# A change to a kernel

A Trainium2 kernel in raw Bass for eight cores. Each change is traced through the code before it is run; then its result is given, and at the end why.

## The inputs

From the reference program:

~~~python
D_MODEL = 1024
BATCH = 8
SEQ = 2048
DEPTH = 2
N_MIXERS = 2
D_FF = 4 * D_MODEL
NORM_EPS = 1e-6
GLA_HEADS = 4
GLA_DK = D_MODEL // 2 // GLA_HEADS
GLA_DV = D_MODEL // GLA_HEADS
GLA_GATE_RANK = 16
GLA_TAU = 16.0
GLA_CHUNK = 64
GLA_IN = 2 * GLA_HEADS * GLA_DK + 2 * D_MODEL + GLA_GATE_RANK
DIFF_HEADS = 8
DIFF_DH = D_MODEL // DIFF_HEADS // 2
DIFF_DV = 2 * DIFF_DH
DIFF_IN = 3 * D_MODEL
ROPE_THETA = 500000.0
ROPE_DIM = DIFF_DH // 4
Q_BLOCK = 128
N_GLA = (DEPTH + 1) // 2
N_DIFF = DEPTH // 2
def setup_inputs(seed: int = 0) -> dict:
    key = jax.random.key(seed)
    ks = jax.random.split(key, 24)
    D = D_MODEL
    nrm = jax.random.normal
    x = nrm(ks[0], (BATCH, SEQ, D), jnp.float32)
    c = nrm(ks[1], (BATCH, D), jnp.float32)
    offsets = jax.random.randint(ks[2], (BATCH, 1), 0, 4096, dtype=jnp.int32)
    positions = (offsets + jnp.arange(SEQ, dtype=jnp.int32)[None, :]).astype(jnp.int32)
    return {
        "x": x,
        "c": c,
        "positions": positions,
        "ada_w": nrm(ks[3], (DEPTH, D, 6 * D), jnp.float32) * (0.5 * D ** -0.5),
        "ada_b": nrm(ks[4], (DEPTH, 6 * D), jnp.float32) * 0.02,
        "norm_g": 1.0 + 0.05 * nrm(ks[5], (DEPTH, 2, D), jnp.float32),
        "mlp_w1": nrm(ks[6], (DEPTH, D, D_FF), jnp.float32) * D ** -0.5,
        "mlp_w2": nrm(ks[7], (DEPTH, D_FF, D), jnp.float32) * D_FF ** -0.5,
        "gla_w_in": nrm(ks[8], (N_GLA, D, GLA_IN), jnp.float32) * D ** -0.5,
        "gla_w_a2": nrm(ks[9], (N_GLA, GLA_GATE_RANK, GLA_HEADS * GLA_DK), jnp.float32) * GLA_GATE_RANK ** -0.5,
        "gla_b_a": 0.5 + 0.1 * nrm(ks[10], (N_GLA, GLA_HEADS * GLA_DK), jnp.float32),
        "gla_b_r": 0.02 * nrm(ks[11], (N_GLA, D), jnp.float32),
        "gla_norm_g": 1.0 + 0.05 * nrm(ks[12], (N_GLA, GLA_DV), jnp.float32),
        "gla_w_o": nrm(ks[13], (N_GLA, D, D), jnp.float32) * D ** -0.5,
        "diff_w_in": nrm(ks[14], (N_DIFF, D, DIFF_IN), jnp.float32) * D ** -0.5,
        "diff_lambda": 0.1 * nrm(ks[15], (N_DIFF, 4, DIFF_DH), jnp.float32),
        "diff_subln_g": 1.0 + 0.05 * nrm(ks[16], (N_DIFF, DIFF_DV), jnp.float32),
        "diff_w_o": nrm(ks[17], (N_DIFF, D, D), jnp.float32) * D ** -0.5,
        "final_g": 1.0 + 0.05 * nrm(ks[18], (D,), jnp.float32),
    }
~~~

## The kernel

This version passes the check below. Parts that the changes do not touch are left out, as marked.

~~~python
import contextlib
import math
import numpy as np
import concourse.bass as bass
import concourse.mybir as mybir
from concourse.bass_utils import run_bass_kernel_spmd
F32 = mybir.dt.float32
BF16 = mybir.dt.bfloat16
I32 = mybir.dt.int32
AF = mybir.ActivationFunctionType
ALU = mybir.AluOpType
AX = mybir.AxisListType
D = 1024
T = 2048
# ... lines 15 to 19 left out
def _block_order():
    order = [("ada", 0, 0), ("ada", 0, 1), ("glaA", 0), ("glaB", 0), ("ada", 0, 2), ("glaA", 1), ("glaB", 1)]
    order += [("ada", 0, n) for n in range(3, 6)]
    order += [("w1", 0, 0), ("w2", 0, 0), ("ada", 1, 0)]
    for g in range(1, 4):
        order += [("w1", 0, g), ("ada", 1, 2 * g - 1), ("w2", 0, g)]
        if g < 3:
            order.append(("ada", 1, 2 * g))
# ... lines 28 to 33 left out
BIDX = {b: i for i, b in enumerate(BLOCKS)}
# ... lines 35 to 51 left out
SEMS = [
    "cstb", "ones", "cact", "adaps", "modrow", "adaT", "modv", "dv",
    "sq", "psq", "ssq", "nln", "rstd", "tmp", "h", "xf",
    "wab", "aproj", "acopy", "aaug", "gz", "getmp", "gsp", "gv", "vtok", "gcum", "geb", "genb", "gr", "grg",
    "gq", "gqd", "gk", "gki", "gkt", "gktok", "gs", "gsT", "gp", "gst", "ges", "gSb", "go", "gsq", "gss",
# ... lines 57 to 72 left out
    def need(self, name, *key):
        return self.sem[name], (1 if self.known is None else self.known[(name,) + key])
# ... lines 75 to 79 left out
    free[b] = freed_by
def x_event(n, tb, k):
    return {1: ("xg", 1, tb, k), 2: ("xm", 0, 3, tb, k), 3: ("xa", 3, tb, k), 4: ("xm", 1, 3, tb, k)}[n]
SLOT = [0, 1, 0, 1, 3, 2, 0, 1, 1, 1] + [{"w1": 1, "w2": 2, "ada": 0}[b[0]] for b in BLOCKS[10:24]] + [1, 0, 1, 0] + [
# ... lines 84 to 86 left out
def w_free(i):
    b = BLOCKS[i]
    if b[0] == "ada":
        return ("adaps", b[1], b[2], 1)
    if b[0] == "glaA":
        return ("gk", 4 * b[1] + 3, 1)
# ... lines 93 to 105 left out
BLK_END = {(h, jq): s for s, (h, jq, kp) in enumerate(STEPS) if kp == jq}
BLK_AT = {s: hq for hq, s in BLK_END.items()}
BLK_SEQ = [BLK_AT[s] for s in sorted(BLK_AT)]
BLK_NO = {BLK_AT[s]: n for n, s in enumerate(sorted(BLK_AT))}
# ... lines 110 to 120 left out
def att_fill():
    fill = [([], []) for _ in range(NSTEP + 80)]
    for s in range(NSTEP):
        h, r = s // 36, s % 36
        if pair_at(s) is not None:
            fill[s + LAG_SS][0].append(("ss", pair_at(s)))
        if h == 7:
            continue
        if h % 2 == 0 and r % 4 < 2 and r < 32:
            fill[s][1].append(("pa", h + 1, r // 4, r % 4))
        if h % 2 and 7 <= r < 31:
            c, t = (r - 7) // 3, (r - 7) % 3
            if t < 2:
                fill[s][1].append(("pa", h + 1, c, t))
            if t != 1:
                fill[s][t // 2].append(("v", h // 2 + 1, 2 * c + t // 2))
    need = {0: (0, 1), 1: (2, 3), 2: (2, 3), 3: (0, 1)}
    queue = []
    for p in range(4):
        for j in (0, 3, 1, 2):
            at = max(BLK_END[(2 * p + 1, a)] for a in need[j]) + LAG_OUT
            queue += [(at, p, j, dch) for dch in range(8)]
    s = 0
    while queue:
        if s >= len(fill):
            fill += [([], []) for _ in range(16)]
        taken = any(item[0] in ("ss", "v") for part in fill[s] for item in part)
        both = s >= 36 * 7
        for part in range(2):
            if queue and queue[0][0] <= s and not taken and (part == 0 or both):
                fill[s][part].append(("o",) + queue.pop(0)[1:])
        s += 1
    while fill and not (fill[-1][0] or fill[-1][1]):
        fill.pop()
    return fill
FILL = att_fill()
HEAD_0 = [("pa", g) for g in range(3)] + [("v", t) for t in range(8)] + [("pa", g) for g in range(3, 8)] + [
    ("v", t) for t in range(8, 16)]
NALL = len(FILL) + 3
O_LAST = {p: max(s for s, parts in enumerate(FILL) for part in parts for item in part if item[:2] == ("o", p))
          for p in range(4)}
O_TAIL = [item[1:] for parts in FILL[NSTEP + 1:] for part in parts for item in part if item[0] == "o"]
O_BANK = {item[1:]: 7 for parts in FILL for part in parts for item in part if item[0] == "o"}
O_BANK.update({key: (0, 1, 2, 3, 6)[n % 5] for n, key in enumerate(O_TAIL)})
def fill_at(s):
    return FILL[s][0] + FILL[s][1] if 0 <= s < len(FILL) else []
def pa_bank(h, g):
# ... lines 168 to 203 stand in the diff
def ada_weights(B, l, nb_, k, half):
    if SLOT[BIDX[("ada", l, nb_)]] == 3:
        return B.hT[:, k, 1024 + half * 512:1536 + half * 512]
    return B.wsl[SLOT[BIDX[("ada", l, nb_)]]][:, k * 1024 + half * 512:k * 1024 + half * 512 + 512]
def pe_ada_rows(pe, T, B, free, l, nb_):
    pe.wait_ge(B.wsem[SLOT[BIDX[("ada", l, nb_)]]], B.wval(BIDX[("ada", l, nb_)]))
    pe.wait_ge(*T.need("cact"))
    pe.wait_ge(*T.need("ones"))
    for half in range(2):
        b = ada_bank(l, nb_, half)
        claim(pe, T, free, b, "modrow", l, nb_, half)
        for k in range(8):
            ins = pe.matmul(B.PS[b][0:1, :], B.cact[:, k:k + 1], ada_weights(B, l, nb_, k, half),
                            start=(k == 0), stop=(k == 7))
        ins.then_inc(*T.done("adaps", l, nb_, half))
def pe_ada_columns(pe, T, B, free, l, nb_):
    b = ada_bank(l, nb_, 2)
    claim(pe, T, free, b, "modv", l, nb_)
    pe.wait_ge(*T.need("modrow", l, nb_, 1))
    for m in range(8):
        ins = pe.matmul(B.PS[b][:, m:m + 1], B.modrow[0:1, m * 128:(m + 1) * 128], B.onesf[0:1, 0:1],
                        start=True, stop=True)
    ins.then_inc(*T.done("adaT", l, nb_))
def pe_ada(pe, T, B, free, l, nb_):
    pe_ada_rows(pe, T, B, free, l, nb_)
    pe_ada_columns(pe, T, B, free, l, nb_)
# ... lines 230 to 251 stand in the diff
def pe_norm_step(pe, T, B, free, n, tb, k):
    b = norm_bank(n, tb)
    if k == 0:
        claim(pe, T, free, b, "nln", n, tb)
    pe.wait_ge(*T.need(*sq_event(n, tb, k)))
    pe.matmul(B.PS[b], B.onesb[:], sq_buffer(B, n, k), start=(k == 0), stop=(k == 7)).then_inc(*T.done("ssq", n, tb, k))
def pe_norm(pe, T, B, free, n, tbs):
    pe.wait_ge(*T.need("ones"))
    for tb in tbs:
        for k in range(8):
            pe_norm_step(pe, T, B, free, n, tb, k)
def pe_mlp(pe, T, B, free, l):
    rot = 0
    for g in range(4):
        blk = BIDX[("w1", l, g)]
        w1 = B.wsl[SLOT[blk]]
        pe.wait_ge(B.wsem[SLOT[blk]], B.wval(blk))
        for tb in range(4):
# ... lines 270 to 285 left out
        for u in range(34):
            tb, dch = u // 8, u % 8
            if u < 32:
                b = rot % 4
                rot += 1
                claim(pe, T, free, b, "xm", l, g, tb, dch)
                for j in range(8):
                    if dch == 0:
                        pe.wait_ge(*T.need("hid", l, g, tb, j))
                    ins = pe.matmul(B.PS[b], w2[:, j * 1024 + dch * 128:j * 1024 + (dch + 1) * 128],
                                    B.hid[:, j, ts_(tb)], start=(j == 0), stop=(j == 7))
                ins.then_inc(*T.done("w2", l, g, tb, dch))
            if g == 3 and u >= 2:
                pe_norm_step(pe, T, B, free, 2 + 2 * l, (u - 2) // 8, (u - 2) % 8)
            if l == 0 and (g, u) in ADA_AT:
                pe_ada_rows(pe, T, B, free, 1, ADA_AT[g, u])
            if l == 0 and (g, u - 4) in ADA_AT:
                pe_ada_columns(pe, T, B, free, 1, ADA_AT[g, u - 4])
# ... lines 304 to 316 left out
    for hh in range(2):
# ... lines 318 to 323 left out
def pe_gla_transposes(pe, T, B, free, n):
    b = GLA_BANK["gkt", n]
# ... lines 326 to 328 left out
        for hh in range(2):
            ins = pe.transpose(out[:, (2 * c + hh) * 128:(2 * c + hh + 1) * 128], B.ki[:, hh, chunk(c)], B.identb)
    ins.then_inc(*T.done("gkt", n))
def pe_gla_aproj(pe, T, B, free, tb):
    b = GLA_BANK["aproj", tb]
# ... lines 334 to 340 left out
    ins.then_inc(*T.done("aproj", tb))
def pe_gla_gates(pe, T, B, free, m):
    g, tb = m // 4, m % 4
    if g == 0:
        pe.wait_ge(*T.need("acopy", tb))
    for c in range(4):
        b = GLA_BANK["gz", m, c // 2]
# ... lines 348 to 352 left out
        if c % 2:
            ins.then_inc(*T.done("gz", m, c // 2))
def pe_gla_out(pe, T, B, free, n, dchs):
    wB = gla_weights(B, n)[1]
    for dch in dchs:
        b = 4 + dch % 4
        claim(pe, T, free, b, "xg", n // 4, n % 4, dch)
        for j4 in range(4):
            if dch == 0:
                pe.wait_ge(*T.need("gog", n, j4))
            ins = pe.matmul(B.PS[b], wB[:, 4096 + j4 * 1024 + dch * 128:4096 + j4 * 1024 + (dch + 1) * 128],
                            B.rg[n % 2][:, j4, :], start=(j4 == 0), stop=(j4 == 3))
        ins.then_inc(*T.done("gw", n // 4, n % 4, dch))
# ... lines 366 to 371 left out
    for hh in range(2):
# ... lines 373 to 375 left out
def pe_gla_v(pe, T, B, free, m, c):
    wA = gla_weights(B, m)[0]
    b = GLA_BANK["gv", m, c]
# ... lines 379 to 383 left out
    ins.then_inc(*T.done("gv", m, c))
# ... lines 385 to 388 left out
def pe_gla_o(pe, T, B, free, n, c):
    for hh in range(2):
# ... lines 391 to 394 left out
        for jj in range(2):
            bo = 4 + hh * 2 + jj
            if c == 0:
                claim(pe, T, free, bo, "gt2", n, hh, jj)
            ins = pe.matmul(B.PS[bo][:, chunk(c)], B.vtok[n % 2][:, c, hh * 256 + jj * 128:hh * 256 + (jj + 1) * 128],
                            B.sTb[:, hh, chunk(c)], start=True, stop=gla_first(n, c))
            if not gla_first(n, c):
                ins = pe.matmul(B.PS[bo][:, chunk(c)], B.Sb[(c + 1) % 2][:, hh, jj * 128:(jj + 1) * 128],
# ... lines 403 to 405 left out
    for hh in range(2):
# ... lines 407 to 415 left out
    for k in range(8):
        ins = pe.matmul(B.PS[b], wt[:, k * width + col:k * width + col + 128], B.hT[:, k, ts_(m % 4)],
                        start=(k == 0), stop=(k == 7))
    ins.then_inc(*T.done(name, m, i))
def pe_gla_ss(pe, T, B, free, n, hh):
    b = GLA_BANK["gss", n, hh]
    claim(pe, T, free, b, "gln", n, hh)
    for jj in range(2):
        pe.wait_ge(*T.need("gsq", n, hh, jj))
        ins = pe.matmul(B.PS[b], B.onesb[:], B.sqb[jj], start=(jj == 0), stop=(jj == 1))
    ins.then_inc(*T.done("gss", n, hh))
def pe_gla(pe, T, B, free):
    for n in range(-1, 9):
        m = n + 1
        now, then = 0 <= n < 8, m < 8
        if now:
            pe_gla_scores(pe, T, B, free, n)
# ... lines 433 to 438 stand in the diff
            pe_gla_out(pe, T, B, free, n - 1, range(4, 6))
        if then:
# ... lines 441 to 448 stand in the diff
            if now:
                pe_gla_state(pe, T, B, free, n, c)
            if then:
                pe_gla_v(pe, T, B, free, m, c)
            if now:
# ... lines 454 to 461 stand in the diff
            if then:
                wA = gla_weights(B, m)[0]
                pe_gla_group(pe, T, B, free, "gq", "gqd", m, hh, wA, 1024, hh * 128)
                pe_gla_group(pe, T, B, free, "gk", "gki", m, hh, wA, 1024, 256 + hh * 128)
            if now:
                pe_gla_ss(pe, T, B, free, n, hh)
        if n == -1:
            pe_norm(pe, T, B, free, 0, (1,))
        if then:
            if m % 4 == 0:
# ... lines 472 to 477 stand in the diff
    col, tb, b = 256 * (g // 4) + 128 * (h % 2), g % 4, pa_bank(h, g)
    if half == 0:
        claim(pe, T, free, b, "at1", h, g)
        pe.wait_ge(B.wsem[SLOT[blk]], B.wval(blk))
    for k in range(4 * half, 4 * half + 4):
        if h == 0 and g < 4:
            pe.wait_ge(*T.need("h", 2, tb, k))
        ins = pe.matmul(B.PS[b], wt[:, k * 768 + col:k * 768 + col + 128], B.hT[:, k, ts_(tb)],
                        start=(k == 0), stop=(k == 7))
    if half == 1:
        ins.then_inc(*T.done("apa", h, g))
def pe_v_group(pe, T, B, free, p, tt):
    blk = BIDX[("att", p)]
    wt = B.wsl[SLOT[blk]]
    claim(pe, T, free, v_bank(p, tt), "avc", p, tt)
    pe.wait_ge(B.wsem[SLOT[blk]], B.wval(blk))
    for k in range(8):
# ... lines 495 to 545 left out
def pe_fill(pe, T, B, free, item):
# ... lines 547 to 555 left out
    else:
        p, j, dch = item[1:]
        wt = B.wsl[SLOT[BIDX[("att", p)]]]
        b = O_BANK[(p, j, dch)]
        claim(pe, T, free, b, "xa", p, j, dch)
        for hh in range(2):
            pe.wait_ge(*T.need("aoT", 4 * (2 * p + hh) + (1 if j in (0, 3) else 3)))
            ins = pe.matmul(B.PS[b], wt[:, 6144 + hh * 1024 + dch * 128:6144 + hh * 1024 + (dch + 1) * 128],
                            B.oT[:, hh, ts_(j)], start=(hh == 0), stop=(hh == 1))
        ins.then_inc(*T.done("ao", p, j, dch))
def pe_att(pe, T, B, free):
# ... lines 567 to 574 left out
            pe.wait_ge(*T.need(*free.pop(b)))
    pe_scores(pe, T, B, 0)
    pe_scores(pe, T, B, 1)
    for s in range(NALL):
        if s + 2 < NSTEP:
            pe_scores(pe, T, B, s + 2)
        if 1 <= s <= NSTEP:
            pe_sums(pe, T, B, s - 1)
        if s == NSTEP:
            for b in range(4):
                free[b] = ("ape", NSTEP - 1)
        for item in (FILL[s][0] if s < len(FILL) else []):
            pe_fill(pe, T, B, free, item)
        if s < NSTEP:
            pe_values(pe, T, B, s)
        for item in (FILL[s][1] if s < len(FILL) else []):
            pe_fill(pe, T, B, free, item)
    for b in (4, 5):
# ... lines 593 to 601 stand in the diff
    pe_att(pe, T, B, free)
    pe_norm(pe, T, B, free, 3, range(1))
    pe_mlp(pe, T, B, free, 1)
def act_ada(act, T, B, l, nb_):
    for half in range(2):
        act.wait_ge(*T.need("adaps", l, nb_, half))
        if nb_ > 0:
            act.wait_ge(*T.need("adaT", l, nb_ - 1))
# ... lines 610 to 616 stand in the diff
def act_rstd(act, T, B, n, tb):
    act.wait_ge(*T.need("ssq", n, tb, 7))
    if n == 0:
        if tb:
            act.wait_ge(*T.need("tmp", 0, tb - 1, 7))
    elif tb > 1:
        act.wait_ge(*(T.need("xf", tb - 2, 7) if n == 4 else T.need("tmp", n, tb - 2, 7)))
    elif n == 2:
        act.wait_ge(*T.need("rng", 3, 10))
    act.activation(rs_buffer(B, n, tb), B.PS[norm_bank(n, tb)], AF.Ln, bias=EPS, scale=1.0 / D).then_inc(*T.done("nln", n, tb))
    act.wait_ge(*T.need("nln", n, tb))
    act.activation(rs_buffer(B, n, tb), rs_buffer(B, n, tb), AF.Exp, scale=-0.5).then_inc(*T.done("rstd", n, tb))
def act_shift(act, T, B, n, tb, k):
    sh = B.modv[:, (n // 2) * 48 + (n % 2) * 24:(n // 2) * 48 + (n % 2) * 24 + 8]
    act.wait_ge(*T.need("tmp", n, tb, k))
    if n == 2 and tb == 0 and k == 0:
        act.wait_ge(*T.need("w1", 0, 3, 3, 7))
    if n == 0 and tb == 2 and k == 0:
# ... lines 635 to 637 left out
def act_norm(act, T, B, n, tbs):
# ... lines 639 to 642 left out
    for tb in tbs:
        for k in range(8):
            if sq_event(n, tb, k)[0] == "sq":
                act_square(act, T, B, n, tb, k)
# ... lines 647 to 650 left out
def act_mlp(act, T, B, l):
    for g in range(4):
        for tb in range(4):
# ... lines 654 to 668 left out
        if g == 3:
            for u in range(43):
                if u < 32:
                    act_square(act, T, B, 2 + 2 * l, u // 8, u % 8)
# ... lines 673 to 676 left out
        if l == 0 and g < 3:
            for u in range(32):
# ... lines 679 to 684 left out
                if (g, u) in ADA_AT:
                    act_ada(act, T, B, 1, ADA_AT[g, u])
def act_gla_gates(act, T, B, m):
    for half in range(2):
        act.wait_ge(*T.need("gz", m, half))
        if m > 0 and half == 0:
            act.wait_ge(*T.need("gcum", m - 1, 1))
        act.activation(B.spf[:, half * 512:half * 512 + 512], B.PS[GLA_BANK["gz", m, half]], AF.Exp,
                       scale=-1.0).then_inc(*T.done("getmp", m, half))
    for half in range(2):
        act.wait_ge(*T.need("getmp", m, half))
        act.activation(B.spf[:, half * 512:half * 512 + 512], B.spf[:, half * 512:half * 512 + 512], AF.Ln,
                       bias=1.0).then_inc(*T.done("gsp", m, half))
def act_gla_state(act, T, B, n, c):
    for hh in range(2):
# ... lines 700 to 704 left out
def act_gla_squares(act, T, B, n, hh):
    act.wait_ge(*T.need("go", n, 3))
    for jj in range(2):
        if hh:
            act.wait_ge(*T.need("gss", n, 0))
        elif n > 0:
            act.wait_ge(*T.need("gss", n - 1, 1))
        act.activation(B.sqb[jj], B.PS[4 + hh * 2 + jj], AF.Square).then_inc(*T.done("gsq", n, hh, jj))
def act_gla_root(act, T, B, n, hh):
    act.wait_ge(*T.need("gss", n, hh))
# ... lines 715 to 718 left out
    act.activation(B.grstd, B.PS[GLA_BANK["gss", n, hh]], AF.Ln, bias=EPS, scale=1.0 / 256).then_inc(
        *T.done("gln", n, hh))
    act.wait_ge(*T.need("gln", n, hh))
    act.activation(B.grstd, B.grstd, AF.Exp, scale=-0.5).then_inc(*T.done("grstd", n, hh))
# ... lines 723 to 728 left out
    if m > 0:
        act.wait_ge(*T.need("gki", m - 1, hh))
    act.activation(B.enb[:, hh, :], B.PS[2 + hh], AF.Exp, scale=-1.0).then_inc(*T.done("genb", m, hh))
def act_gla(act, T, B):
    for n in range(-1, 8):
        m = n + 1
        now, then = n >= 0, m < 8
        early = n in (0, 1)
        if now:
            act.wait_ge(*T.need("gkt", n))
            if n > 0:
                act.wait_ge(*T.need("gp", n - 1, 3))
            act.activation(B.ktok.rearrange("p c h f -> p (c h f)"), B.PS[GLA_BANK["gkt", n]].bitcast(BF16),
                           AF.Copy).then_inc(*T.done("gktok", n))
        if m < 4:
            act.wait_ge(*T.need("aproj", m))
            act.wait_ge(*T.need("aaug"))
            act.activation(B.a_aug[32:48, ts_(m)], B.PS[GLA_BANK["aproj", m]][32:48, :], AF.Copy).then_inc(
# ... lines 747 to 754 stand in the diff
            if then:
                act.wait_ge(*T.need("gv", m, c))
                if m >= 2:
                    act.wait_ge(*T.need("go", m - 2, c))
                act.activation(B.vtok[m % 2][:, c, :], B.PS[GLA_BANK["gv", m, c]], AF.Copy).then_inc(
                    *T.done("vtok", m, c))
            if c == 1 and early:
                act_rstd(act, T, B, 0, n + 2)
        if early:
            for k in range(4):
                act_shift(act, T, B, 0, n + 2, k)
        if now:
            act_gla_squares(act, T, B, n, 0)
        if then:
            act_gla_decays(act, T, B, m, 0)
            act_gla_decays(act, T, B, m, 1)
        if early:
            for k in range(4, 6):
                act_shift(act, T, B, 0, n + 2, k)
        if now:
            act_gla_squares(act, T, B, n, 1)
            act_gla_root(act, T, B, n, 0)
        if early:
            for k in range(6, 8):
                act_shift(act, T, B, 0, n + 2, k)
        if now:
            act_gla_root(act, T, B, n, 1)
        if n == -1:
            act_rstd(act, T, B, 0, 1)
        for jj in range(4):
            if then:
                act.wait_ge(*T.need("gr", m, jj))
                if m >= 2:
                    act.wait_ge(*T.need("gw", (m - 2) // 4, (m - 2) % 4, 7))
                bc = SM_BR + (m // 4) * 4 + jj
                act.activation(B.rg[m % 2][:, jj, :], B.PS[GLA_BANK["gr", m, jj]], AF.Silu,
                               bias=B.sm[:, bc:bc + 1]).then_inc(*T.done("grg", m, jj))
# ... lines 792 to 797 stand in the diff
def act_qn(act, T, B, h, g):
    act.wait_ge(*T.need("apa", h, g))
    if (h, g) != (0, 0):
        act.wait_ge(B.rotsem, 64 * (8 * h + g))
    act.activation(B.qn, B.PS[pa_bank(h, g)], AF.Copy).then_inc(*T.done("aqn", h, g))
def act_att(act, T, B):
    for g in range(8):
        act_qn(act, T, B, 0, g)
    for s in range(NALL):
        if s < NSTEP:
            h, jq, kp = STEPS[s]
            act.wait_ge(*T.need("as", s))
            if s >= 3:
                act.wait_ge(*T.need("asum", s - 3))
            if kp < jq:
                act.activation(B.pT[s % 3], B.Sset[:, s % 2], AF.Exp, scale=0.125).then_inc(*T.done("ape", s))
            else:
                act.activation(B.pT[s % 3][:, :, 0:256], B.Sset[:, s % 2, :, 0:256], AF.Exp, scale=0.125)
# ... lines 816 to 827 left out
            act.activation(B.c_rl[n % 2], B.c_rl[n % 2], AF.Exp, scale=-1.0).then_inc(*T.done("arl", n))
        n = pair_at(s - LAG_SQ)
        if n is not None:
            act.wait_ge(*T.need("ad", n, 1))
            if n >= 1:
                act.wait_ge(*T.need("ass", n - 1))
            act.activation(B.c_sq, B.c_d, AF.Square).then_inc(*T.done("asq", n))
        n = pair_at(s - LAG_LN)
        if n is not None:
            act.wait_ge(*T.need("ass", n))
            if n >= 1:
                act.wait_ge(*T.need("aoT", n - 1))
            act.activation(B.c_ln, B.PS[7], AF.Ln, bias=EPS, scale=1.0 / 128).then_inc(*T.done("aln", n))
        n = pair_at(s - LAG_RSTD)
        if n is not None:
            act.wait_ge(*T.need("aln", n))
            act.activation(B.c_ln, B.c_ln, AF.Exp, scale=-0.5).then_inc(*T.done("arstd", n))
# ... lines 845 to 853 stand in the diff
    act_norm(act, T, B, 1, range(1))
    act_mlp(act, T, B, 0)
    act_att(act, T, B)
    act_norm(act, T, B, 3, range(1))
    act_mlp(act, T, B, 1)
def dve_ada(dve, T, B, l, nb_):
    c0 = l * 48 + nb_ * 8
    dve.wait_ge(*T.need("adaT", l, nb_))
    dve.tensor_tensor(B.modv[:, c0:c0 + 8], B.PS[ada_bank(l, nb_, 2)][:, 0:8], B.sm[:, SM_AB + c0:SM_AB + c0 + 8],
                      ALU.add).then_inc(*T.done("modv", l, nb_))
def dve_scales(dve, T, B, l, halves):
    mo = l * 48
    dve.wait_ge(*T.need("modv", l, 1 + 3 * halves[-1]))
    if l:
        dve.wait_ge(*T.need("tmp", 1, 3, 7))
    for half in halves:
        dve.scalar_tensor_tensor(B.dv[:, half * 8:half * 8 + 8], B.modv[:, mo + 8 + 24 * half:mo + 16 + 24 * half], 1.0,
                                 B.sm[:, SM_NG + (2 * l + half) * 8:SM_NG + (2 * l + half) * 8 + 8],
                                 ALU.add, ALU.mult).then_inc(*T.done("dv", l, half))
def dve_scale_norm(dve, T, B, n, tb, k):
    if k == 0:
        dve.wait_ge(*T.need("rstd", n, tb))
    if n == 4:
# ... lines 877 to 883 stand in the diff
        dve.wait_ge(*T.need("h", n, tb - 1, k + 8 - ahead))
    else:
        dve.wait_ge(*T.need("dv", n // 2, n % 2))
        if n == 2:
            dve.wait_ge(*T.need("rope", 3, 1))
    if n == 0:
        dve.wait_ge(B.xsem[tb], 16)
    dve.scalar_tensor_tensor(tmp_buffer(B, n, k), B.xT[:, k, ts_(tb)], B.dv[:, (n % 2) * 8 + k:(n % 2) * 8 + k + 1],
                             rs_buffer(B, n, tb),
                             ALU.mult, ALU.mult).then_inc(*T.done("tmp", n, tb, k))
def dve_norm(dve, T, B, n, tbs):
    for tb in tbs:
        for k in range(8):
            dve_scale_norm(dve, T, B, n, tb, k)
def dve_mlp(dve, T, B, l):
    gate = B.modv[:, l * 48 + 40:l * 48 + 48]
    for g in range(4):
        for tb in range(4):
# ... lines 902 to 911 left out
        for u in range(43 if g == 3 else 32):
            tb, dch = u // 8, u % 8
            if u < 32:
                dve.wait_ge(*T.need("w2", l, g, tb, dch))
                if g > 0:
                    dve.wait_ge(*T.need("xm", l, g - 1, tb, dch))
                b = ((g * 8 + 4 + tb) * 8 + dch) % 4
                dve.scalar_tensor_tensor(B.xT[:, dch, ts_(tb)], B.PS[b], gate[:, dch:dch + 1],
                                         B.xT[:, dch, ts_(tb)], ALU.mult, ALU.add).then_inc(
                    *T.done("xm", l, g, tb, dch))
            if g == 3 and u >= 11:
                dve_scale_norm(dve, T, B, 2 + 2 * l, (u - 11) // 8, (u - 11) % 8)
            if l == 0:
# ... lines 925 to 927 left out
                if (g, u - 4) in ADA_AT:
                    dve_ada(dve, T, B, 1, ADA_AT[g, u - 4])
# ... lines 930 to 938 left out
    for hh in range(2):
# ... lines 940 to 950 left out
def dve_gla_gated(dve, T, B, n, hh):
    dve.wait_ge(*T.need("grstd", n, hh))
    for jj in range(2):
        if hh:
            dve.wait_ge(*T.need("gog", n, jj))
        elif n > 0:
            dve.wait_ge(*T.need("gog", n - 1, 2 + jj))
        dve.scalar_tensor_tensor(B.gt[jj], B.PS[4 + hh * 2 + jj], B.sm[:, SM_GNG + jj:SM_GNG + jj + 1], B.grstd,
                                 ALU.mult, ALU.mult).then_inc(*T.done("gt2", n, hh, jj))
    for jj in range(2):
        dve.wait_ge(*T.need("gt2", n, hh, jj))
        dve.wait_ge(*T.need("grg", n, hh * 2 + jj))
        dve.tensor_tensor(B.rg[n % 2][:, hh * 2 + jj, :], B.gt[jj], B.rg[n % 2][:, hh * 2 + jj, :], ALU.mult).then_inc(
            *T.done("gog", n, hh * 2 + jj))
def dve_gla(dve, T, B):
    gate = B.modv[:, 16:24]
    for n in range(-1, 9):
        m = n + 1
        now, then = 0 <= n < 8, m < 8
        early = n in (0, 1)
        if now:
            for hh in range(2):
                dve.wait_ge(*T.need("gs", n, hh))
                if n > 0:
                    dve.wait_ge(*T.need("go", n - 1, 3))
                dve.tensor_tensor(B.sTb[:, hh, :].rearrange("p (c f) -> p c f", c=4),
                                  B.PS[2 + hh].rearrange("p (c f) -> p c f", c=4),
                                  B.trib.unsqueeze(1).broadcast_to([128, 4, 128]), ALU.mult).then_inc(
                    *T.done("gsT", n, hh))
        if n >= 1:
            g, tb = (n - 1) // 4, (n - 1) % 4
            if n == 1:
                dve.wait_ge(*T.need("modv", 0, 2))
            for dch in range(8):
                dve.wait_ge(*T.need("gw", g, tb, dch))
                if g:
# ... lines 987 to 992 stand in the diff
            dve.tensor_copy(B.es, B.eb[:, :, 511:512].rearrange("p h o -> p (h o)")).then_inc(*T.done("ges", n))
# ... lines 994 to 1001 stand in the diff
                dve.wait_ge(*T.need("geb", m, hh))
                if now:
                    dve.wait_ge(*T.need("go", n, 3))
                dve.scalar_tensor_tensor(B.qd[:, hh, :], B.PS[GLA_BANK["gq", m, hh]], 128.0 ** -0.5, B.eb[:, hh, :],
                                         ALU.mult, ALU.mult).then_inc(*T.done("gqd", m, hh))
                dve.wait_ge(*T.need("gk", m, hh))
                dve.wait_ge(*T.need("genb", m, hh))
                if now:
                    dve.wait_ge(*T.need("gkt", n))
                dve.tensor_tensor(B.ki[:, hh, :], B.PS[GLA_BANK["gk", m, hh]], B.enb[:, hh, :], ALU.mult).then_inc(
                    *T.done("gki", m, hh))
            if early:
                for k in range(4 + 2 * hh, 6 + 2 * hh):
                    dve_scale_norm(dve, T, B, 0, n + 2, k)
        if now:
            for hh in range(2):
                dve_gla_gated(dve, T, B, n, hh)
# ... lines 1019 to 1022 left out
def dve_rope(dve, T, B, tb, step):
# ... lines 1024 to 1036 left out
    part = (m - 1) % 5
    if part == 0:
# ... lines 1039 to 1046 left out
    if part == 1:
        dve.tensor_copy(B.rki, B.rkf).then_inc(*T.done("rng", tb, m))
    elif part == 2:
        dve.tensor_copy(B.rkf, B.rki).then_inc(*T.done("rng", tb, m))
    elif part == 3:
# ... lines 1052 to 1078 left out
def dve_evictions(dve, T, B, gate, items):
    for item in items:
# ... lines 1081 to 1084 left out
        if item[0] == "o":
            p, j, dch = item[1:]
            dve.wait_ge(*T.need("ao", p, j, dch))
            dve.scalar_tensor_tensor(B.xT[:, dch, ts_(j)], B.PS[O_BANK[item[1:]]], gate[:, dch:dch + 1],
                                     B.xT[:, dch, ts_(j)], ALU.mult, ALU.add).then_inc(*T.done("xa", p, j, dch))
# ... lines 1090 to 1137 left out
def dve_program(dve, T, B):
# ... lines 1139 to 1154 left out
    for nb_ in range(2):
        dve_ada(dve, T, B, 0, nb_)
# ... lines 1157 to 1164 left out
def pool_weights(pool, T, B, first, last):
    for i in range(first, last):
        if W_BEFORE[i] is not None:
            pool.wait_ge(*T.need(*w_free(W_BEFORE[i])))
        if BLOCKS[i] == ("glaA", 1):
            pool.wait_ge(*T.need("h", 0, 3, 7))
        if SLOT[i] == 3:
            pool.dma_start(out=B.hT[:, :, 1024:2048], in_=B.wblk_d[i].rearrange("p (k c) -> p k c", k=8)).then_inc(
                B.wsem[3], 16)
        else:
            pool.dma_start(out=B.wsl[SLOT[i]], in_=B.wblk_d[i]).then_inc(B.wsem[SLOT[i]], 16)
def pool_rotate_sum(pool, T, B, h, g):
    pool.wait_ge(B.rotsem, 64 * (8 * h + g + 1))
    pool.tensor_tensor(B.t2, B.qp, B.S_[:, ts_(g % 4)], ALU.mult).then_inc(*T.done("at2", h, g))
    pool.wait_ge(*T.need("at2", h, g))
    pool.wait_ge(*T.need("at1", h, g))
    dst = (B.q_ if g < 4 else B.k_)[h % 2]
    if g % 4 == 0 and h >= 2:
        pool.wait_ge(*T.need("as", 36 * (h - 1) - 1))
    pool.tensor_tensor(dst[:, ts_(g % 4)], B.t1, B.t2, ALU.add).then_inc(*T.done("aqk", h, g))
# ... lines 1185 to 1191 stand in the diff
                pool.wait_ge(B.xsem[tb], 16)
            if sq_free(n, tb, k):
                pool.wait_ge(*T.need(*sq_free(n, tb, k)))
            elif n == 1:
                pool.wait_ge(*T.need("xg", 1, 3, 7))
            elif n == 3:
                pool.wait_ge(*T.need("xa", 3, 2, 7))
            pool.tensor_tensor(sq_buffer(B, n, k), B.xT[:, k, ts_(tb)], B.xT[:, k, ts_(tb)], ALU.mult).then_inc(
                *T.done("psq", n, tb, k))
# ... lines 1201 to 1209 stand in the diff
    pool_weights(pool, T, B, m0 + 3, a0 + 2)
    pool.wait_ge(*T.need("qpz"))
    for g in range(8):
        pool_rotate_sum(pool, T, B, 0, g)
    for s in range(2, NALL):
        for p in range(2):
            if s == O_LAST[p] + 2:
                pool_weights(pool, T, B, a0 + 2 + p, a0 + 3 + p)
        if s == O_LAST[2] + 2:
            pool_weights(pool, T, B, a0 + 4, a0 + 5)
        for item in fill_at(s - 3):
            if item[0] == "pa" and item[3] == 1:
                pool_rotate_sum(pool, T, B, item[1], item[2])
        if s - LAG_NRM in BLK_AT:
            n = BLK_NO[BLK_AT[s - LAG_NRM]]
            pool.wait_ge(B.rbsem[n % 2], 64 * (n // 2 + 1))
            pool.wait_ge(*T.need("acp", n))
# ... lines 1227 to 1229 left out
    pool_weights(pool, T, B, a0 + 5, a0 + 7)
    pool_squares(pool, T, B, 3)
    pool_weights(pool, T, B, a0 + 7, NBLK)
# ... lines 1233 to 1240 left out
def sp_att(sp, T, B):
    for g in range(8):
        sp_rotate(sp, T, B, 0, g)
    for s in range(NALL):
# ... lines 1245 to 1247 left out
        if s - 4 in BLK_AT:
# ... lines 1249 to 1252 left out
            for i in range(2):
                for half in range(2):
                    sp.dma_start(out=B.c_rb[n % 2][64 * half:64 * half + 64, i * 256:(i + 1) * 256],
                                 in_=B.c_rl[n % 2][64 * i:64 * i + 64, :]).then_inc(B.rbsem[n % 2], 16)
def sp_program(sp, T, B):
    sp.dma_start(out=B.sm[:], in_=B.sm_d).then_inc(B.smsem, 16)
    sp.dma_start(out=B.cstf[:], in_=B.cst_d).then_inc(B.cstsem, 16)
    sp.dma_start(out=B.xT[:, :, ts_(0)], in_=B.xv[:, :, ts_(0)]).then_inc(B.xsem[0], 16)
    sp.dma_start(out=B.waf, in_=B.wa_d).then_inc(B.wasem, 16)
    sp.dma_start(out=B.wa2f, in_=B.wa2_d).then_inc(B.wa2sem, 16)
    for tb, name in ((1, ("ada", 0, 1)), (2, ("glaB", 0)), (3, ("ada", 0, 2))):
        sp.wait_ge(B.wsem[SLOT[BIDX[name]]], B.wval(BIDX[name]))
        sp.dma_start(out=B.xT[:, :, ts_(tb)], in_=B.xv[:, :, ts_(tb)]).then_inc(B.xsem[tb], 16)
    sp.wait_ge(*T.need("h", 1, 3, 7))
    sp.dma_start(out=B.lrow, in_=B.rw_d).then_inc(B.rwsem, 16)
    for tb in range(4):
# ... lines 1269 to 1272 left out
    for tb in range(4):
# ... lines 1274 to 1277 left out
def program(known):
    nc = bass.Bass("TRN2", target_bir_lowering=False)
    B = Tiles()
    xT_d = nc.dram_tensor("xT", [D, T_], F32, kind="ExternalInput").ap()
    B.pos_d = nc.dram_tensor("pos", [1, T_], F32, kind="ExternalInput").ap()
    B.sm_d = nc.dram_tensor("sm", [128, NSM], F32, kind="ExternalInput").ap()
    B.rw_d = nc.dram_tensor("rw", [1, 256], F32, kind="ExternalInput").ap()
    B.wa_d = nc.dram_tensor("wa", [128, 8 * 48], F32, kind="ExternalInput").ap()
    B.wa2_d = nc.dram_tensor("wa2", [48, 512], F32, kind="ExternalInput").ap()
    B.cst_d = nc.dram_tensor("cst", [128, 512], F32, kind="ExternalInput").ap()
    B.wblk_d = nc.dram_tensor("wblk", [NBLK, 128, 8192], F32, kind="ExternalInput").ap()
    out_d = nc.dram_tensor("outT", [D, T_], F32, kind="ExternalOutput").ap()
    B.xv = xT_d.rearrange("(k p) t -> p k t", p=128)
    B.ov = out_d.rearrange("(k p) t -> p k t", p=128)
    with contextlib.ExitStack() as es:
        def sb(name, shape, dt):
            return es.enter_context(nc.sbuf_tensor(name, shape, dt))
        B.xT = sb("xTs", [128, 8, T_], F32)
        B.hT = sb("hTs", [128, 8, T_], BF16)
        wsl = [sb("wsl%d" % i, [128, 8192], BF16) for i in range(2)]
        B.trinegf = sb("trinegf", [128, 128], F32)[:]
        B.cstb = sb("cstb", [128, 512], BF16)
        B.onesb = sb("onesb", [128, 128], BF16)
        B.onesf = sb("onesf", [128, 128], F32)
        B.sm = sb("sms", [128, NSM], F32)
        B.modv = sb("modv", [128, 96], F32)
        B.dv = sb("dvs", [128, 64], F32)
        B.cact = sb("cact", [128, 8], BF16)
        B.lamv = sb("lamv", [128, 8], F32)
        U = sb("U", [128, UEND + 8192], BF16)
        B.wsl = [wsl[0][:], wsl[1][:], U[:, UEND:UEND + 8192]]
        ps = es.enter_context(nc.psum_tensor("ps", [128, 4096], F32))
        B.PS = [ps[:, i * 512:(i + 1) * 512] for i in range(8)]
        B.Sset = ps[:, 0:2048].rearrange("p (s i c) -> p s i c", s=2, i=2)
        B.wsem = [es.enter_context(nc.semaphore("d_w%d" % i)) for i in range(4)]
        B.xsem = [es.enter_context(nc.semaphore("d_x%d" % k)) for k in range(4)]
        B.smsem = es.enter_context(nc.semaphore("d_sm"))
        B.cstsem = es.enter_context(nc.semaphore("d_cst"))
        B.wasem = es.enter_context(nc.semaphore("d_wa"))
        B.wa2sem = es.enter_context(nc.semaphore("d_wa2"))
        B.rwsem = es.enter_context(nc.semaphore("d_rw"))
        B.rotsem = es.enter_context(nc.semaphore("d_rot"))
        B.rbsem = [es.enter_context(nc.semaphore("d_rb%d" % i)) for i in range(2)]
        B.possem = es.enter_context(nc.semaphore("d_pos"))
        B.outsem = es.enter_context(nc.semaphore("d_out"))
        B.wval = lambda i: 16 * W_COUNT[i]
        T = Tally(nc, es, known)
        B.identb = B.cstb[:, 0:128]
        B.trib = B.cstb[:, 128:256]
        B.permb = B.cstb[:, 384:512]
        B.negmb = B.cstb[:, 256:384]
        def Ub(off, n):
            return U[:, off:off + n]
        def Uf(off, n):
            return U[:, off:off + 2 * n].bitcast(F32)
        B.modrow = U[0:1, 28160:30208].bitcast(F32)
        B.sq = [Ub(NO + i * 512, 512) for i in range(2)]
        B.sq8 = [Ub(23552 + i * 512, 512) for i in range(8)]
        B.rs = [Uf(NO + 1024 + i * 1024, 512) for i in range(2)]
        B.tmp = [Uf(NO + 3072 + i * 1024, 512) for i in range(2)]
        B.hid = U[:, 0:16384].rearrange("p (j t) -> p j t", j=8)
        B.msq = [Uf(16384 + i * 1024, 512) for i in range(2)]
        o = 0
        B.rg = [U[:, o + i * 2048:o + (i + 1) * 2048].rearrange("p (j t) -> p j t", j=4) for i in range(2)]; o += 4096
        B.waf = Uf(o, 384)
        B.wa2f = U[0:48, o + 768:o + 1792].bitcast(F32)
        B.cstf = Uf(o + 1792, 512)
        B.gt = [Uf(o + i * 1024, 512) for i in range(2)]; o += 2048
        B.Tf = Uf(o, 512).rearrange("p (h f) -> p h f", h=2); o += 1024
        B.grstd = Uf(o, 512); o += 1024
        B.sqb = [Ub(o + i * 512, 512) for i in range(2)]; o += 1024
        B.eb = Uf(o, 1024).rearrange("p (h t) -> p h t", h=2); o += 2048
        B.qd = Ub(o, 1024).rearrange("p (h t) -> p h t", h=2); o += 1024
        B.ki = Ub(o, 1024).rearrange("p (h t) -> p h t", h=2); o += 1024
        B.ktok = Ub(o, 1024).rearrange("p (c h f) -> p c h f", c=4, h=2); o += 1024
        vt1 = Ub(o, 2048).rearrange("p (c f) -> p c f", c=4); o += 2048
        B.sTb = Ub(o, 1024).rearrange("p (h t) -> p h t", h=2); o += 1024
        B.Sb = [Ub(o + i * 512, 512).rearrange("p (h f) -> p h f", h=2) for i in range(2)]; o += 1024
        assert o == NO
        B.spf = Uf(o, 1024); o += 2048
        B.enb = Uf(o, 1024).rearrange("p (h t) -> p h t", h=2); o += 2048
        B.vtok = [Ub(o, 2048).rearrange("p (c f) -> p c f", c=4), vt1]; o += 2048
        B.a_aug = U[0:48, o:o + 2048]; o += 2048
        B.wab = Ub(o, 384); o += 384
        B.wa2b = U[0:48, o:o + 512]; o += 512
# ... lines 1363 to 1371 stand in the diff
        B.rkf = B.tmp[0]
        B.rki = B.tmp[1].bitcast(I32)
        B.q_ = [Ub(i * 2048, 2048) for i in range(2)]
        B.k_ = [Ub(4096 + i * 2048, 2048) for i in range(2)]
        B.v_ = [Ub(8192 + i * 4096, 4096).rearrange("p (t f) -> p t f", t=16) for i in range(2)]
        B.pT = [Ub(16384 + i * 1024, 1024).rearrange("p (i c) -> p i c", i=2) for i in range(3)]
        B.oT = Ub(19456, 4096).rearrange("p (h t) -> p h t", h=2)
        B.C_ = Ub(23552, 2048)
        B.S_ = Ub(25600, 2048)
        B.t1 = Uf(27648, 512)
        B.t2 = Uf(28672, 512)
        B.qn = Ub(29696, 512)
        assert 30208 <= UEND
        o = UEND
        B.c_o = [Uf(o + i * 1024, 512) for i in range(2)]; o += 2048
        B.c_rl = [Uf(o + i * 512, 256) for i in range(2)]; o += 1024
        B.c_rb = [Uf(o + i * 1024, 512) for i in range(2)]; o += 2048
        B.c_d = Uf(o, 512); o += 1024
        B.c_sq = Ub(o, 512); o += 512
        B.c_ln = Uf(o, 512); o += 1024
        B.qp = Ub(o, 512); o += 512
        assert o <= UEND + 8192
        B.lrow = U[0:1, 27648:28160].bitcast(F32)
        B.lsum = B.lamv[0:1, 2:8]
# ... lines 1396 to 1408 left out
def _prep_shared(inp):
# ... lines 1410 to 1418 left out
    for bi, name in enumerate(BLOCKS):
        kind = name[0]
        if kind == "ada":
            _, l, nb_ = name
            blocks[bi] = _kmaj(ada_w[l][:, nb_ * 1024:(nb_ + 1) * 1024])
# ... lines 1424 to 1482 left out
def kernel(x, c, positions, ada_w, ada_b, norm_g, mlp_w1, mlp_w2,
# ... lines 1484 to 1494 left out
    for b in range(NB):
        sm = sh["sm"].copy()
        sm[:, SM_C:SM_C + 8] = c[b].reshape(8, 128).T
        in_maps.append(dict(xT=np.ascontiguousarray(x[b].T), pos=np.ascontiguousarray(positions[b:b + 1]).view(np.float32),
# ... lines 1499 to 1505 left out
~~~

## The check

Each version is built for the chip and then run in the instruction-level simulator with its race detector on. The run must end, and the outputs must be finite and agree with the reference within bounds. A version can fail by a data race, a semaphore race, a deadlock, NaN or inf, wrong values, a read of memory that it has not written, or a refusal by the build. The simulator fills memory that was never written with NaN and refuses most reads of bytes that still belong to an earlier tile.

## Change 1, to the kernel above

~~~diff
--- before.py
+++ after.py
@@ -168,36 +168,51 @@
     return 6 if h else g % 2
 def v_bank(p, tt):
     return 7 if p else 2 + tt % 4
-GLA_ADA = {0: 2, 4: 3, 5: 4, 6: 5}
+GLA_ADA_ROWS = {4: 3, 5: 4, 6: 5}
+GLA_ADA_COLUMNS = {5: 3, 6: 4, 7: 5}
 def gla_banks():
-    users = [("ssq", 0)] + [("ada", nb_, part) for nb_ in range(2) for part in range(3)]
+    bank, turn = {}, 0
+    def users(*names):
+        nonlocal turn
+        for name in names:
+            bank[name] = turn
+            turn = 1 - turn
+    users(*[("ada", 0, part) for part in range(3)])
+    users(("ssq", 0))
+    users(*[("ada", 1, part) for part in range(3)])
     for n in range(-1, 8):
         m = n + 1
         if n >= 0:
-            users.append(("gkt", n))
+            users(("gkt", n))
+        if n in GLA_ADA_COLUMNS:
+            users(("ada", GLA_ADA_COLUMNS[n], 2))
         if m < 4:
-            users.append(("aproj", m))
+            users(("aproj", m))
         if m < 8:
-            users += [("gz", m, half) for half in range(2)]
-        if n in GLA_ADA:
-            users += [("ada", GLA_ADA[n], part) for part in range(2)]
+            users(("gz", m, 0), ("gz", m, 1))
+        if n == 0:
+            users(("ada", 2, 0), ("ada", 2, 1))
         for c in range(4):
             if m < 8:
-                users.append(("gv", m, c))
+                users(("gv", m, c))
             if c == 0 and n in (0, 1):
-                users.append(("ssq", n + 2))
-        if n in GLA_ADA:
-            users.append(("ada", GLA_ADA[n], 2))
+                users(("ssq", n + 2))
+        if n == 0:
+            users(("ada", 2, 2))
         for hh in range(2):
             if m < 8:
-                users += [("gq", m, hh), ("gk", m, hh)]
-            if n >= 0:
-                users.append(("gss", n, hh))
+                users(("gq", m, hh), ("gk", m, hh))
+            bank["gss", n, hh] = 2 + hh
         if n == -1:
-            users.append(("ssq", 1))
+            users(("ssq", 1))
         if m < 8:
-            users += [("gr", m, jj) for jj in range(4)]
-    return {user: i % 2 for i, user in enumerate(users)}
+            users(("gr", m, 0), ("gr", m, 1))
+            bank["gr", m, 2] = 2
+            users(("gr", m, 3))
+        if n in GLA_ADA_ROWS:
+            users(("ada", GLA_ADA_ROWS[n], 0))
+            bank["ada", GLA_ADA_ROWS[n], 1] = 3
+    return bank
 GLA_BANK = gla_banks()
 def ada_bank(l, nb_, part):
     return (4, 5, 4)[part] if l else GLA_BANK["ada", nb_, part]
@@ -230,22 +245,18 @@
 def norm_bank(n, tb):
     return tb % 2 + 6 if n else GLA_BANK["ssq", tb]
 def sq_event(n, tb, k):
-    return ("psq" if n == 0 or n in (1, 3) and (k % 2 or tb) else "sq", n, tb, k)
+    return ("psq" if n in (0, 1, 3) and (k % 2 or tb) else "sq", n, tb, k)
 def sq_buffer(B, n, k):
     if n == 0:
-        return B.sq4[k % 4]
+        return B.sq8a[k]
     return B.sq8[k] if n in (1, 3) else B.sq[k % 2]
 def rs_buffer(B, n, tb):
     return B.rs[tb % 2] if n else B.rs0
 def tmp_buffer(B, n, k):
-    return B.tmp[k % 2] if n else B.tmp4[k % 4]
+    return B.tmp[k % 2] if n else B.tmp3[k % 3]
 def sq_free(n, tb, k):
-    if n in (1, 3):
+    if n in (0, 1, 3):
         return ("ssq", n, tb - 1, k) if tb else None
-    if n == 0 and k >= 4:
-        return ("ssq", n, tb, k - 4)
-    if n == 0:
-        return ("ssq", n, tb - 1, k + 4) if tb else None
     if k >= 2:
         return ("ssq", n, tb, k - 2)
     return ("ssq", n, tb - 1, k + 6) if tb else None
@@ -433,6 +444,8 @@
             pe_gla_transposes(pe, T, B, free, n)
         if n >= 1:
             pe_gla_out(pe, T, B, free, n - 1, range(4))
+        if n in GLA_ADA_COLUMNS:
+            pe_ada_columns(pe, T, B, free, 0, GLA_ADA_COLUMNS[n])
         if m < 4:
             pe_gla_aproj(pe, T, B, free, m)
         if n >= 1:
@@ -441,8 +454,8 @@
             pe_gla_gates(pe, T, B, free, m)
         if n >= 1:
             pe_gla_out(pe, T, B, free, n - 1, range(6, 8))
-        if n in GLA_ADA:
-            pe_ada_rows(pe, T, B, free, 0, GLA_ADA[n])
+        if n == 0:
+            pe_ada_rows(pe, T, B, free, 0, 2)
         if then and m % 4 == 0:
             pe_gla_weights(pe, T, B, "glaA", m // 4)
         for c in range(4):
@@ -454,8 +467,8 @@
                 pe_gla_o(pe, T, B, free, n, c)
             if c == 0 and n in (0, 1):
                 pe_norm(pe, T, B, free, 0, (n + 2,))
-        if n in GLA_ADA:
-            pe_ada_columns(pe, T, B, free, 0, GLA_ADA[n])
+        if n == 0:
+            pe_ada_columns(pe, T, B, free, 0, 2)
         if then:
             pe_gla_decays(pe, T, B, free, m)
         for hh in range(2):
@@ -472,6 +485,8 @@
                 pe_gla_weights(pe, T, B, "glaB", m // 4)
             for jj in range(4):
                 pe_gla_group(pe, T, B, free, "gr", "grg", m, jj, gla_weights(B, m)[1], 512, jj * 128)
+        if n in GLA_ADA_ROWS:
+            pe_ada_rows(pe, T, B, free, 0, GLA_ADA_ROWS[n])
 def pe_qk_group(pe, T, B, free, h, g, half):
     blk = BIDX[("att", h // 2)]
     wt = B.wsl[SLOT[blk]]
@@ -593,9 +608,9 @@
         free[b] = ("acp", 63) if b == 4 else ("acl", 63)
 def pe_program(pe, T, B):
     free = {}
+    pe_ada(pe, T, B, free, 0, 0)
     pe_norm(pe, T, B, free, 0, range(1))
-    for nb_ in range(2):
-        pe_ada(pe, T, B, free, 0, nb_)
+    pe_ada(pe, T, B, free, 0, 1)
     pe_gla(pe, T, B, free)
     pe_norm(pe, T, B, free, 1, range(1))
     pe_mlp(pe, T, B, free, 0)
@@ -610,7 +625,10 @@
         act.activation(B.modrow[0:1, half * 512:half * 512 + 512], B.PS[ada_bank(l, nb_, half)][0:1, :], AF.Copy).then_inc(
             *T.done("modrow", l, nb_, half))
 def act_square(act, T, B, n, tb, k):
-    act.wait_ge(*T.need(*x_event(n, tb, k)))
+    if n == 0:
+        act.wait_ge(B.xsem[tb], 16)
+    else:
+        act.wait_ge(*T.need(*x_event(n, tb, k)))
     if sq_free(n, tb, k):
         act.wait_ge(*T.need(*sq_free(n, tb, k)))
     act.activation(sq_buffer(B, n, k), B.xT[:, k, ts_(tb)], AF.Square).then_inc(*T.done("sq", n, tb, k))
@@ -747,8 +765,8 @@
                 *T.done("acopy", m))
         if then:
             act_gla_gates(act, T, B, m)
-        if n in GLA_ADA:
-            act_ada(act, T, B, 0, GLA_ADA[n])
+        if n == 0:
+            act_ada(act, T, B, 0, 2)
         for c in range(4):
             if now:
                 act_gla_state(act, T, B, n, c)
@@ -792,6 +810,8 @@
             if n == -1:
                 act_shift(act, T, B, 0, 1, 2 * jj)
                 act_shift(act, T, B, 0, 1, 2 * jj + 1)
+        if n in GLA_ADA_ROWS:
+            act_ada(act, T, B, 0, GLA_ADA_ROWS[n])
 def act_rope(act, T, B, tb, which):
     act.wait_ge(*T.need("rng", tb, 1 + 5 * which + 4))
     act.activation((B.S_, B.C_)[which][:, ts_(tb)], B.rkf, AF.Sin).then_inc(*T.done("rope", tb, which))
@@ -845,9 +865,11 @@
 def act_program(act, T, B):
     act.wait_ge(B.smsem, 16)
     act.activation(B.cact[:], B.sm[:, SM_C:SM_C + 8], AF.Silu).then_inc(*T.done("cact"))
+    act_ada(act, T, B, 0, 0)
+    for k in range(0, 8, 2):
+        act_square(act, T, B, 0, 0, k)
     act_rstd(act, T, B, 0, 0)
-    for nb_ in range(2):
-        act_ada(act, T, B, 0, nb_)
+    act_ada(act, T, B, 0, 1)
     for k in range(8):
         act_shift(act, T, B, 0, 0, k)
     act_gla(act, T, B)
@@ -877,7 +899,7 @@
         dve.scalar_tensor_tensor(B.xT[:, k, ts_(tb)], B.xT[:, k, ts_(tb)], B.sm[:, SM_FG + k:SM_FG + k + 1], B.rs[tb % 2],
                                  ALU.mult, ALU.mult).then_inc(*T.done("xf", tb, k))
         return
-    ahead = 2 if n else 4
+    ahead = 2 if n else 3
     if k >= ahead:
         dve.wait_ge(*T.need("h", n, tb, k - ahead))
     elif tb > 0:
@@ -987,6 +1009,8 @@
                     dve.wait_ge(*T.need("xg", 0, tb, dch))
                 dve.scalar_tensor_tensor(B.xT[:, dch, ts_(tb)], B.PS[4 + dch % 4], gate[:, dch:dch + 1],
                                          B.xT[:, dch, ts_(tb)], ALU.mult, ALU.add).then_inc(*T.done("xg", g, tb, dch))
+        if n in GLA_ADA_COLUMNS:
+            dve_ada(dve, T, B, 0, GLA_ADA_COLUMNS[n])
         if now:
             for c in range(4):
                 dve_gla_state(dve, T, B, n, c)
@@ -994,8 +1018,8 @@
         if early:
             for k in range(4):
                 dve_scale_norm(dve, T, B, 0, n + 2, k)
-        if n in GLA_ADA:
-            dve_ada(dve, T, B, 0, GLA_ADA[n])
+        if n == 0:
+            dve_ada(dve, T, B, 0, 2)
         for hh in range(2):
             if then:
                 dve.wait_ge(*T.need("gq", m, hh))
@@ -1185,7 +1209,7 @@
     pool.wait_ge(*T.need("aqk", h, g))
 def pool_squares(pool, T, B, n, tbs=range(4)):
     for tb in tbs:
-        for k in range(1, 8, 2) if n and tb == 0 else range(8):
+        for k in range(8) if tb else range(1, 8, 2):
             if n:
                 pool.wait_ge(*T.need(*x_event(n, tb, k)))
             else:
@@ -1201,9 +1225,9 @@
 def pool_program(pool, T, B):
     a0 = BIDX[("att", 0)]
     m0 = BIDX[("w1", 0, 0)]
-    pool_weights(pool, T, B, 0, 2)
+    pool_weights(pool, T, B, 0, 3)
     pool_squares(pool, T, B, 0, range(1))
-    pool_weights(pool, T, B, 2, 5)
+    pool_weights(pool, T, B, 3, 5)
     pool_squares(pool, T, B, 0, range(1, 4))
     pool_weights(pool, T, B, 5, m0 + 3)
     pool_squares(pool, T, B, 1)
@@ -1363,9 +1387,9 @@
         B.es = Uf(o, 2); o += 4
         assert o <= 28160
         o = UEND
-        B.sq4 = [Ub(o + i * 512, 512) for i in range(4)]; o += 2048
+        B.sq8a = [Ub(o + i * 512, 512) for i in range(8)]; o += 4096
         B.rs0 = Uf(o, 512); o += 1024
-        B.tmp4 = [Uf(o + i * 1024, 512) for i in range(4)]; o += 4096
+        B.tmp3 = [Uf(o + i * 1024, 512) for i in range(3)]; o += 3072
         assert o <= UEND + 8192
         B.posb = B.rs[0].bitcast(I32)
         B.ang = B.rs[1]
~~~

### Trace

1. Hunks in order.
- `gla_banks`: banks 0/1 alternate by `turn`; `gss` goes to banks 2/3, `gr` jj 2 to bank 2, ada rows part 1 (nb 3 to 5) to bank 3. Rows now fall at n = 4, 5, 6 and columns at n = 5, 6, 7.
- `sq_event`, `sq_buffer`, `tmp_buffer`, `sq_free`: norm 0 uses `sq8a` and `tmp3`; its even k of tb 0 move to ScalarE.
- `pe_gla`: columns after `pe_gla_out(range(4))`, rows at the iteration's end, nb 2 still at n = 0.
- `pe_program`: ada 0 before norm tb 0.
- `act_square`, `act_gla`, `act_program`: xsem wait, moved `act_ada`, four squares before `act_rstd`.
- `dve_scale_norm`: `ahead` 4 becomes 3.
- `dve_gla`: `dve_ada` for columns after the `xg` loop.
- `pool_squares`, `pool_program`: odd k only for tb 0; three weight blocks first.
- Layout: `sq8a`, `rs0`, `tmp3` at UEND.

2. Layout. 4096 + 1024 + 3072 = 8192 elements, so `assert o <= UEND + 8192` holds with equality. The region is also weight slot 2, first loaded by block 5, `("glaA", 1)`, which waits for `T.need("h", 0, 3, 7)`. That last shift follows the last read of `tmp3`, and through it the last reads of `rs0` and `sq8a`. Closed.

3. Start-up. Does Pool's third block, glaA0 in slot 0, block the squares? If `W_BEFORE` names the slot's previous block, it waits for `("adaps", 0, 0, 1)`. PE now starts with `pe_ada(0, 0)`, which needs only weights, `cact` and `ones`, so no square is needed first. Banks run ada 0: 0, 1, 0; `ssq` 0: 1; ada 1: 0, 1, 0. `ssq` 0 waits for `modrow 0 0 1`, which ScalarE issues first. Ada 1 part 1 on bank 1 waits for `nln 0 0`, and `act_rstd(0, 0)` stands before `act_ada(0, 1)`. No cycle.

4. Squares. For tb 0, ScalarE writes k = 0, 2, 4, 6 after `act.wait_ge(B.xsem[tb], 16)`, and Pool writes 1, 3, 5, 7. PE waits on `sq` or `psq` by the same predicate. Pool at tb 1 writes buffer k after `("ssq", 0, 0, k)`, which follows the reading matmul. Every buffer is written before its read. Closed.

5. `tmp3`. With three buffers, k = 0 of the next tb reuses buffer 0, last read by shift k = 6. The wait is `T.need("h", n, tb - 1, k + 8 - ahead)`, which is h 5, one short; k = 1 waits for h 6 while buffer 1 was last read by shift 7. k = 2 waits for h 7 and needs only h 5. Is this a race?
DVE at k = 0 first waits for `rstd 0 tb`. ScalarE issues `act_rstd(0, 1)` after all tb 0 shifts, `act_rstd(0, 2)` at n = 0 after the tb 1 shifts of n = -1, and `act_rstd(0, 3)` at n = 1 after all tb 2 shifts of n = 0. The Trainium skill's PSUM page describes ScalarE's queue as strict FIFO and engine-attached updates as firing on completion. It does not state in-order completion for ScalarE in so many words, so the ordering is likely rather than stated outright. The kernel's untagged diagonal `Exp` into `pT`, having no increment of its own, also suggests that later ScalarE completions are relied on. A small possibility of a reported race remains.

6. New DVE waits inside early n. k = 3 now waits for h 0 of its own tb, which ScalarE issues after its c loop. DVE has already issued `dve_gla_state` for all four c, so that loop can finish. k = 7 waits for h 4, which ScalarE issues after both decays; PE's decays precede its gq and gk groups. No cycle is visible.

7. Banks 2 and 3. `gss(n, 0)` follows the decays of m on PE, and ScalarE does both decays before `act_gla_root(n, 0)`. `gr` jj 2 claims bank 2 behind `gln n 0`, and ScalarE does both roots before the `gr` reads. Rows at n = 4 put part 1 in bank 3 behind `gln 4 1`; `act_ada` frees it at the end of ScalarE's iteration 4. Nothing suspicious in the printed order.

8. Weight timing. ada 3, in slot 1, replaces glaB0, whose last use is `pe_gla_out(3, ...)` at n = 4, before the rows at the end of n = 4. Rows 4 at n = 5 need `adaT` 3, whose columns precede them in n = 5. `modrow` is not overwritten early, because `act_ada` waits for `adaT` of nb - 1.

9. Columns at n = 5, m = 6. The bank users in order are `("gkt", 5)` at turn t, `("ada", 3, 2)` at 1 - t, no `aproj` since m is 6, `("gz", 6, 0)` at t, `("gz", 6, 1)` at 1 - t. Thus the column product and the second gate half share one bank whatever t is.
PE order in that iteration:
- `pe_gla_out(pe, T, B, free, n - 1, range(4))`
- `pe_ada_columns(pe, T, B, free, 0, GLA_ADA_COLUMNS[n])`, where `claim(pe, T, free, b, "modv", l, nb_)` makes `modv 0 3` the release of the bank
- `pe_gla_out(..., range(4, 6))`
- `pe_gla_gates(pe, T, B, free, m)`
- `pe_gla_out(..., range(6, 8))`

10. When is `modv 0 3` produced? DVE's `dve_ada(dve, T, B, 0, GLA_ADA_COLUMNS[n])` stands after the whole `for dch in range(8)` loop. That loop waits `dve.wait_ge(*T.need("gw", g, tb, dch))`, with g = 1 and tb = 0, for dch 0 to 7. The increments for dch 6 and 7 come from `pe_gla_out(range(6, 8))`, behind the gates on PE.

11. Running it. PE issues gw 0 to 3, the columns, then gw 4 and 5; banks 4 and 5 are released by xg 0 and 1, which DVE supplies. DVE advances through xg 5 and stops on gw 6. PE enters the gates: c = 0 uses bank t, released by `gktok 5` from ScalarE, so c = 0 and 1 go through. At c = 2, `b = GLA_BANK["gz", m, c // 2]` is the columns' bank, and its claim waits for `modv 0 3`. DVE gives that only after gw 7, and PE gives gw 6 and 7 only after c = 2 and 3. PE waits on DVE and DVE waits on PE.

12. Can something break the cycle? The claim lines inside `pe_gla_gates` are left out, as is the top of `claim`, but `claim` ends in `free[b] = freed_by` and the gate bank is a rotating one that needs its previous reader finished. If no claim stood there, the gate matmul would overwrite the bank before DVE's read, also a failure. Both engines take these waits in program order, so no schedule helps. Iteration n = 6 has the same shape; n = 7 has no gates since m = 8. At n = 0, nb 2 does not suffer, because its `dve_ada` and columns stay after the c loop.

13. Weighing. Space, start-up, square buffers and banks 2/3 close. The `tmp3` wait is off by one, but the rstd wait probably covers it. The cycle `gz 6 1` → `modv 0 3` → `gw 1 0 6` → `gz 6 1` occurs on every schedule. The forecast is that PE and VectorE stop for ever in iteration n = 5 and the version fails by deadlock.

Verdict before the run: it deadlocks (chance of passing: 4 in 100).

### Result

The version deadlocked.

~~~text
DeadlockException: Deadlock detected!
simulate(): machine quiescent with 5 timeline(s) still parked — deadlock:
  Core 0: PE waits for DVE, DVE waits for PE.
  Core 0: PE is stuck at I-3614 (EventSemaphore, just before kernel.py:361): s_modv (Sem124) is 3 and must be >= 4. DVE I-20705 (TensorTensor, kernel.py:884) would add 1, but comes 7 instructions after I-20698, where DVE is stuck; 8 more instructions would add to it.
  Core 0: DVE is stuck at I-20698 (EventSemaphore, just before kernel.py:1010): s_gw (Sem167) is 38 and must be >= 39. PE I-3621 (Matmult, kernel.py:374) would add 1, but comes 7 instructions after I-3614, where PE is stuck; 25 more instructions would add to it.
  Core 0: ACT is stuck at I-16959 (EventSemaphore, just before kernel.py:710): s_gz (Sem138) is 13 and must be >= 14. PE I-3616 (Matmult, kernel.py:361) would add 1, but comes 2 instructions after I-3614, where PE is stuck; 2 more instructions would add to it.
  Core 0: SP is stuck at I-54 (EventSemaphore, just before kernel.py:1291): s_h (Sem132) is 32 and must be >= 64. ACT I-17210 (Activation, kernel.py:654) would add 1, but comes 251 instructions after I-16959, where ACT is stuck; 95 more instructions would add to it.
  Core 0: PL is stuck at I-989 (EventSemaphore, just before kernel.py:1199): s_adaps (Sem121) is 8 and must be >= 10. PE I-3837 (Matmult, kernel.py:231) would add 1, but comes 223 instructions after I-3614, where PE is stuck; 15 more instructions would add to it.
~~~

## Trying a fix

Step 11 found this cycle. PE at 361 is the second gate half's claim for s_modv 4, which is modv 0 3. DVE at 1010 waits for s_gw 39 (32 + 7, dch 6). `dve_ada` must precede the dch loop.

~~~diff
--- before.py
+++ after.py
@@ -1004,4 +1004,6 @@
             if n == 1:
                 dve.wait_ge(*T.need("modv", 0, 2))
+            if n in GLA_ADA_COLUMNS:
+                dve_ada(dve, T, B, 0, GLA_ADA_COLUMNS[n])
             for dch in range(8):
                 dve.wait_ge(*T.need("gw", g, tb, dch))
@@ -1010,6 +1012,4 @@
                 dve.scalar_tensor_tensor(B.xT[:, dch, ts_(tb)], B.PS[4 + dch % 4], gate[:, dch:dch + 1],
                                          B.xT[:, dch, ts_(tb)], ALU.mult, ALU.add).then_inc(*T.done("xg", g, tb, dch))
-        if n in GLA_ADA_COLUMNS:
-            dve_ada(dve, T, B, 0, GLA_ADA_COLUMNS[n])
         if now:
             for c in range(4):
~~~

At n = 5, 6 and 7 the columns follow only gw 0 to 3, which need VectorE results of the previous iteration, so adaT arrives before any xg of this one. VectorE then frees the bank before the gates claim it. The order of the modv counts stays. Remaining risks are the `tmp3` wait, which rests on ScalarE's order, and left-out uses of banks or modulation later on. Chance of passing: 82 in 100.

The patched version passed the check.

The run bears out that the cycle is gone at n = 5 and 6; n = 7 had none, since no gates follow its columns. The patched version was not run on a chip. It cures the fault and keeps the new schedule. In exchange, VectorE's evictions of n = 5, 6 and 7 now wait for the columns. The try's "`dve_ada` must precede the dch loop" is too strong: a place inside the loop, ahead of the wait for dch 6, would also break the cycle.

## Why change 1 failed

A bank's release has to be reachable on its engine without work that PE issues after that bank's next claim. The rule follows from the waits that both engines take in program order. Before the change, the columns stood after the c loop on PE, behind all eight output groups and the gates, so VectorE could finish its evictions first. A chip would likely hang too: the Trainium skill's debugging page names unsatisfiable semaphore waits as a cause.

The trace in hindsight. The forecast was right. Steps 9 to 11 decided it: the shared bank, the `modv` release and the order of `gw` against the gates.

Step 3 says that `pe_ada(0, 0)` needs only weights, `cact` and `ones`; its columns also wait for `modrow 0 0 1` from ScalarE. The `adaps 0 0 1` that Pool waits for comes before them, so its conclusion holds.

Step 12 admitted that the gates' claim was left out; the first message settles that a wait for `modv` stands there. Step 11's release by `gktok 5` follows from the bank order, but its claim is also in left-out lines. Step 5's one-short `h` wait stands unchanged in the patched version, where the check reported nothing; that settles nothing about a chip.

To carry over. When a rotating PSUM bank gains a new user inside an existing PE sequence, check that the engine releasing it reaches that release before any wait on work PE issues after the bank's next claim.
